# A change to a kernel

A Trainium2 kernel in raw Bass. Each change is traced through the code before it is run; then its result is given, and at the end why.

## The inputs

From the reference program:

~~~python
D_MODEL = 2048
BATCH = 1
SEQ = 512
DEPTH = 1
DEC_BATCH = 8
DEC_SEQ = 8
PAST_LEN = 1024
PAGE_SIZE = 128
N_HEADS = 8
HEAD_DIM = 64
V_DIM = 2 * HEAD_DIM
QK_COLS = N_HEADS * 2 * HEAD_DIM
ATTN_WIDTH = N_HEADS * V_DIM
Q_BLOCK = 128
SUBLN_EPS = 1e-5
MASK_VALUE = -1e30
POOL_WINDOWS = (2, 4, 8, 16)
N_POOL_GROUPS = len(POOL_WINDOWS)
POOL_WIDTH = D_MODEL // 2
POOL_GROUP_DIM = POOL_WIDTH // N_POOL_GROUPS
POOL_STATE = max(POOL_WINDOWS) - 1
N_BRANCHES = 2
GATE_COLS = N_BRANCHES * D_MODEL
IN_COLS = 2 * QK_COLS + ATTN_WIDTH + POOL_WIDTH + GATE_COLS
PEER_HEADS = 8
PEER_KEYS = 128
PEER_EXPERTS = PEER_KEYS * PEER_KEYS
PEER_HALF = 128
PEER_QDIM = 2 * PEER_HALF
PEER_TOPK = 16
PEER_BLOCK = 128
NORM_EPS = 1e-6
kernel_name = "diffattn_pool_peer_hybrid_step"
~~~

The reference program's inputs, by name, type and shape:

~~~text
x_prompt: float32 [1, 512, 2048]
x_sample: float32 [8, 8, 2048]
cache_k: float32 [1, 80, 128, 8, 2, 64]
cache_v: float32 [1, 80, 128, 8, 128]
state_pool: float32 [1, 8, 15, 1024]
page_table: int32 [8, 8]
norm1_g: float32 [1, 2048]
w_in: float32 [1, 2048, 8192]
b_gate: float32 [1, 4096]
lambda_q1: float32 [1, 64]
lambda_k1: float32 [1, 64]
lambda_q2: float32 [1, 64]
lambda_k2: float32 [1, 64]
subln_g: float32 [1, 128]
w_attn_branch: float32 [1, 1024, 2048]
pool_w: float32 [1, 4, 256, 256]
pool_scale: float32 [1, 1024]
w_pool_branch: float32 [1, 1024, 2048]
w_out: float32 [1, 2048, 2048]
norm2_g: float32 [1, 2048]
w_peer_q: float32 [1, 2048, 2048]
peer_sub_keys: float32 [1, 8, 2, 128, 128]
peer_u: float32 [1, 16384, 2048]
peer_v: float32 [1, 16384, 2048]
norm_f_g: float32 [2048]
~~~

## The kernel

This version passes the check below. Parts that the changes do not touch are left out, as marked.

~~~python
import math
import numpy as np
import concourse.bass as bass
from concourse import mybir
from contextlib import ExitStack
F = mybir.dt.float32
R = mybir.dt.float32r
I32 = mybir.dt.int32
U32 = mybir.dt.uint32
ALU = mybir.AluOpType
ACT = mybir.ActivationFunctionType
AX = mybir.AxisListType
P = 128
D = 2048
KD = D // P
SEQ, DB, DT = 512, 8, 8
NS = DB * DT
T = SEQ + NS
TH = T // 2
TB = 5
H, HD, VD = 8, 64, 128
PAGES = 8
POOLW, PSTATE = 1024, 15
WINDOWS = (2, 4, 8, 16)
PH, PK, TOPK = 8, 128, 16
# ... lines 26 to 28 left out
T_P, T_Q, T_K, T_V, T_G = 0, 8, 16, 24, 32
N_IN = 64
QUARTERS = 4
N_BR, N_OUT, N_PQ = 16, 16, 16
G_BR = N_IN
G_OUT = G_BR + N_BR
G_PQ = G_OUT + N_OUT
G_U = G_PQ + N_PQ
N_W = G_U
N_U = PK
NTOK_G = 8
SEL_TILES = 6
G_FIRST = SEL_TILES * TB
TV = 384
N_SP = T - TV
N_G = TV // NTOK_G
GB = 64
SP_BLOCKS = ((0, 32, 3), (32, 16, 43))
N_BATCH = sum(nb for _, nb, _ in SP_BLOCKS)
SP_PAIR = {pair + i * 6 // 5: first + i for first, nb, pair in SP_BLOCKS for i in range(nb)}
SP_LAST = {pair + (nb - 1) * 6 // 5: k for k, (_, nb, pair) in enumerate(SP_BLOCKS)}
N_PAIR = N_U // 2
# ... lines 51 to 59 stand in the diff
H_EARLY = PK * GB // T
COLS = 4
V_LAG = 20
# ... lines 63 to 68 left out
def hybrid_step(nc, x_prompt, x_sample, cache_k, cache_v, state_pool, page_table, norm1_g, w_in, b_gate,
# ... lines 70 to 73 left out
    with ctx:
        ctx.enter_context(nc.allow_non_contiguous_dma("columns of gains and biases"))
        BASE = (nc.sbuf_base + 63) // 64 * 64
        U = KD * T * 4
        A_ACT, A_MAIN = 0, 2 * U
        A_RING = 3 * U
        A_CONST = A_RING + 6 * KD * P * 4
        A_X = A_CONST + 4352
        class Region:
            def __init__(self, at, end):
                self.at, self.end = BASE + at, BASE + end
            def __call__(self, name, shape, dt=F):
                size = int(np.prod(shape[1:])) * 4
                t = nc.alloc_sbuf_tensor_at(name, shape, dt, offset=self.at)
                self.at += (size + 31) // 32 * 32
                assert self.at <= self.end, (name, self.at - self.end)
                return t
        END = nc.sbuf_usable_end // 32 * 32 - BASE
        r = Region(A_ACT, A_MAIN)
# ... lines 93 to 106 stand in the diff
        w_lo = [r(f"w_lo{s}", [P, KD, P], R) for s in range(2)]
        r = Region(A_CONST, A_X)
        ident = r("ident", [P, P])
        ones = r("ones", [P, P])
        masks_at = r.at - BASE
        mask_diag = r("mask_diag", [P, P])
        mask_new = r("mask_new", [P, 112])
        iota_at = r.at - BASE
        iota_f = r("iota_f", [P, P])
# ... lines 116 to 124 left out
        page_rows = r("page_rows", [P, DB * PAGES], U32)
        col_i = r("col_i", [P, 5], I32)
        col_f = r("col_f", [P, 10])
        lam_v = r("lam_v", [P, 4])
        lam_c = r("lam_c", [P, 2])
# ... lines 130 to 135 stand in the diff
        v_nat = r("v_nat", [P, TB, H * VD])
        pT = r("pT", [P, 8, T])
        k_stage = r("k_stage", [P, TB, P])
        r = Region(A_MAIN, A_RING)
        x_in = [r(f"x_in{tb}", [P, D]) for tb in range(4)]
        xt_out = [Region(A_MAIN + s * D * 4, A_RING)(f"xt_out{s}", [P, KD, P]) for s in range(2)]
# ... lines 142 to 188 left out
        iaT = r("iaT", [P, T])
        ibT = r("ibT", [P, T])
        gT = r("gT", [P, T])
# ... lines 192 to 194 left out
        q_ev = r("q_ev", [P, 2, T])
# ... lines 196 to 203 left out
        tp = r("tp", [P, PH, TOPK], U32)
        tpa = r("tpa", [P, 2, PH * TOPK], U32)
        tpf = r("tpf", [P, 2, PH * TOPK])
        oh = r("oh", [P, PH * TOPK, 16])
# ... lines 208 to 215 stand in the diff
        turned = [Region(A_MAIN + PK * GB * 4, A_RING)("turned0", [P, KD // 2, P]), Region(END - 4096, END)("turned1", [P, KD // 2, P])]
        r = Region(A_ACT, A_MAIN)
        v_hi = [r(f"v_hi{s}", [P, D], R) for s in range(4)]
        v_lo = [r(f"v_lo{s}", [P, D], R) for s in range(4)]
        r = Region(A_RING, A_CONST)
        v_raw = [r(f"v_raw{s}", [P, D]) for s in range(2)]
# ... lines 222 to 229 left out
        a_back = [r(f"a_back{s}", [P, TV]) for s in range(2)]
        g_back = [r(f"g_back{s}", [P, TV]) for s in range(2)]
        e_gate = r("e_gate", [P, N_SP])
# ... lines 233 to 243 left out
        pair = [ctx.enter_context(nc.psum_tensor(f"pair{i}", [P, 2, 512], F)) for i in range(2)]
        quad = ctx.enter_context(nc.psum_tensor("quad", [P, 4, 512], F))
        pair += [quad[:, 2 * i:2 * i + 2, :] for i in range(2)]
        def halves(n):
            return pair[n][:, :, 0:TH]
        def as_halves(t):
            return t.rearrange("p (a t) -> p a t", a=2)
        xT_dram = nc.dram_tensor("xT_dram", [KD, P, T], F).ap()
        hT_dram = nc.dram_tensor("hT_dram", [KD, P, T], F).ap()
# ... lines 253 to 263 stand in the diff
        def sem(name):
            return ctx.enter_context(nc.semaphore(name))
        const_in = sem("const_in")
# ... lines 267 to 275 left out
        hi_done, lo_done, tile_done = sem("hi_done"), sem("lo_done"), sem("tile_done")
# ... lines 277 to 282 left out
        pool_out = sem("pool_out")
# ... lines 284 to 293 left out
        NORMS = ("n1", "sub", "n2", "nf")
        sq_done, n_sqrt = ({k: sem(f"{n}_{k}") for k in NORMS} for n in ("sq_done", "n_sqrt"))
        sq_used, n_var, n_val = ({k: sem(f"{n}_{k}") for k in NORMS[1:]} for n in ("sq_used", "n_var", "n_val"))
        n_hi, n_lo = ({k: sem(f"{n}_{k}") for k in NORMS[:3]} for n in ("n_hi", "n_lo"))
        back_in = [sem(f"back_in{s}") for s in range(4)]
        merged_sum, mg_hi, mg_lo = sem("merged_sum"), sem("mg_hi"), sem("mg_lo")
        sk_in = [sem(f"sk_in{s}") for s in range(2)]
        sk_tmm, sk_tev, q_evd, sc_mm, sc_ev, top_done = (
            sem(n) for n in ("sk_tmm", "sk_tev", "q_evd", "sc_mm", "sc_ev", "top_done"))
        gx_in, gx_exp, sel_done, sel_tmm, sel_tev = (
            sem(n) for n in ("gx_in", "gx_exp", "sel_done", "sel_tmm", "sel_tev"))
        hT_saved, hT_back = [sem(f"hT_saved{s}") for s in range(2)], sem("hT_back")
        oh_v, gm_mm, gm_ev = (sem(n) for n in ("oh_v", "gm_mm", "gm_ev"))
        h_spread = sem("h_spread")
        gm_out = [sem(f"gm_out{s}") for s in range(2)]
        u_turn, u_hi, u_lo, a_done, a_gelu = (sem(n) for n in ("u_turn", "u_hi", "u_lo", "a_done", "a_gelu"))
        h_placed = [sem(f"h_placed{s}") for s in range(2)]
        a_out = [sem(f"a_out{s}") for s in range(2)]
        e_wval, e_mm, e_taken, e_turned, e_added = (sem(n) for n in ("e_wval", "e_mm", "e_taken", "e_turned", "e_added"))
        ag_in = [sem(f"ag_in{s}") for s in range(2)]
# ... lines 314 to 336 left out
        def raw_count(g):
            n = sum(1 if m < G_BR else 2 if m < G_OUT else 1 if m < G_PQ else NQ for m in range(g % 2, g + 1, 2))
            return 16 * n
        U_RAW = [raw_count(N_W - 2 + s) for s in range(2)]
        V_RAW = [U_RAW[s] + 16 * NQ * N_U // 2 for s in range(2)]
        h_mm, H_MM, h_ev, H_EV, h_saved, H_SAVED = xr_mm, TB, xr_ev, 2 * TB, pool_out, 16 * (2 + DB)
        h_in, H_IN = x_loaded[0:H_RING], 32
# ... lines 344 to 350 stand in the diff
            return [COLS * first + nb * j + b - first for j in range(COLS)], b - first
        def value_parts(n):
            return first_hi[n] if n < 2 else v_hi[n % 4], first_lo if n == 0 else v_lo[n % 4]
# ... lines 354 to 360 left out
        def page_of(n):
            bp, i = divmod(n, 2 * PAGES)
            half, i = divmod(i, PAGES)
# ... lines 364 to 377 left out
        def weight_views(i, bb):
            o = 2 * DT * bb
            if i < 4:
                half, s_ = divmod(i, 2)
# ... lines 382 to 397 left out
        def _(sp):
# ... lines 399 to 421 left out
            for g in range(2, G_U):
# ... lines 423 to 430 left out
                if T_G <= g - 3 < N_IN:
                    n = g - 3 - T_G
                    sp.wait_ge(out_act, 8 + n + 1)
                    sp.dma_start(gate_dram[n], tmp[:, n % 2, :]).then_inc(gate_out[n % 2], 16)
            def load_u(n, s):
                for q in range(NQ):
                    ds = slice(q * KD * QR, (q + 1) * KD * QR)
                    src = u_tiles[:, :, n, ds] if isinstance(n, int) else u_tiles[:, :, bass.ds(n, 1), ds].rearrange("c e a d -> c e (a d)")
                    sp.dma_start(w_raw[s][quadrant(q), :, :].rearrange("p k c -> p (k c)").rearrange("p (e d) -> p e d", e=NQ),
# ... lines 440 to 446 stand in the diff
            load_u(0, 0)
            load_u(1, 1)
# ... lines 449 to 485 stand in the diff
            sp.wait_ge(top_done, N_PQ + 3)
            for s in range(2):
                sp.wait_ge(a_out[s], 16)
                load_weights(s)
            sp.wait_ge(u_turn, 2 * N_U - 2)
            load_v(0)
            store_gelu(N_U - 3)
            sp.wait_ge(u_turn, 2 * N_U)
            load_v(1)
            store_gelu(N_U - 2)
            sp.wait_ge(u_lo, 2 * N_U)
# ... lines 497 to 516 left out
        def _(pool):
# ... lines 518 to 565 left out
            def gather(dst, cache, b, g_, s):
                n = b * PAGES + g_
                pool.indirect_dma_start(out=dst[:, :], out_offset=None, in_=cache,
                                        in_offset=bass.IndirectOffsetOnAxis(ap=page_rows[:, n:n + 1], axis=0)
# ... lines 570 to 600 left out
            for n in range(N_BR):
                if n >= 2:
                    pool.wait_ge(merged_sum, n - 1)
                pool.dma_start(back[:, n % 2, :], gate_dram[n]).then_inc(back_in[n % 2], 16)
                pool.dma_start(back[:, 2 + n % 2, :], gate_dram[KD + n]).then_inc(back_in[2 + n % 2], 16)
            for s in range(2):
                pool.wait_ge(xT_saved[s], 16 * (3 - s))
            for m in range(N_OUT):
# ... lines 609 to 612 left out
                pool.dma_start(back[:, m % 2, :], xT_dram[m]).then_inc(back_in[m % 2], 16)
            pool.wait_ge(out_dve, 24 + N_OUT)
            for t in range(N_PQ):
# ... lines 616 to 645 stand in the diff
                                            in_offset=bass.IndirectOffsetOnAxis(ap=e_row[:, t:t + 1], axis=0)
                                            ).then_inc(e_in[b % 2][j], 16)
# ... lines 648 to 653 stand in the diff
                else:
                    g.memset(e_w[b % 2][:, :, :], 0.0).then_inc(e_wval, 1)
                    pool.wait_ge(e_wval, 2 * b + 1)
                g.tensor_tensor(e_w[b % 2][:, :, c], e_act[:, at], e_gate[:, at], ALU.mult).then_inc(e_wval, 1)
            pool.wait_ge(top_done, N_PQ + 3)
            pool.wait_ge(acc_ps, KD)
            for s in range(2):
# ... lines 661 to 666 stand in the diff
            for b in range(N_BATCH):
                pool.wait_ge(e_mm, b + 1)
                if b + 2 < N_BATCH:
                    weigh(b + 2)
# ... lines 671 to 679 stand in the diff
            act.dma_start(g_row[:, :], norm1_g.broadcast_to([P, D])).then_inc(g_in, 16)
            def spread(tb):
                w = tokens(tb)
                act.wait_ge(x_loaded[tb], 16)
                a.activation(x_junk[0:w, :], x_in[tb][0:w, :], ACT.Square, accum_out=x_stat[0:w, tb:tb + 1]).then_inc(sq_done["n1"], 1)
# ... lines 685 to 687 left out
                a.activation(x_stat[0:w, TB + tb:TB + tb + 1], x_stat[0:w, tb:tb + 1], ACT.Sqrt,
                             bias=x_stat[0:w, 3 * TB:], scale=1.0 / D).then_inc(n_sqrt["n1"], 1)
# ... lines 690 to 694 left out
            def split_hi(g):
# ... lines 696 to 698 left out
                a.copy(w_hi[g % 2][:, :, :], w_raw[g % 2][:, :, :]).then_inc(hi_done, 1)
# ... lines 700 to 710 left out
            def root(key, n):
                act.wait_ge(n_var[key], n)
# ... lines 713 to 720 stand in the diff
                act.wait_ge(nat_mm, i + 1)
                if i < 8:
                    if i:
                        act.wait_ge(k_out, 32 * i)
                    dst, c = k_stage, 0
                else:
                    if i == 8:
                        act.wait_ge(pw_mm, 8)
                        act.wait_ge(pool_out, 16 * (2 + DB))
                    dst, c = v_nat, (i - 8) * P
                a.copy(dst[:, 0:4, c:c + P], pair[2][:, 0, :].rearrange("p (b c) -> p b c", c=P)).then_inc(nat_ev, 1)
                a.copy(dst[0:NS, 4, c:c + P], pair[2][0:NS, 1, 0:P]).then_inc(nat_ev, 1)
# ... lines 733 to 785 left out
            for u in range(4 * H):
# ... lines 787 to 792 left out
                for c in range(2):
                    a.activation(pp[u % 2][:, c, 0:nk], pair[3 * (u % 2)][:, c, 0:nk], ACT.Exp,
                                 bias=p_stat[:, u % 2, 2 + c:3 + c],
                                 accum_out=p_stat[:, u % 2, 4 + c:5 + c]).then_inc(pa_exp, 1)
# ... lines 797 to 822 left out
            def exponents(bp):
                act.wait_ge(sa_max, bp + 1)
                for s_ in range(2):
                    a.activation(sp_[:, s_, :], sp_[:, s_, :], ACT.Exp, bias=s_stat[:, 2 + s_:3 + s_],
                                 accum_out=s_stat[:, 4 + s_:5 + s_]).then_inc(sa_exp, 1)
# ... lines 828 to 897 left out
            for t in range(N_PQ):
# ... lines 899 to 904 left out
                a.copy(skT[:, t % 2, :], pair[2 + t % 2][:, 1, P:2 * P]).then_inc(sk_tev, 1)
# ... lines 906 to 908 left out
            def u_high(n, s, first=False):
                for i in range(2):
# ... lines 911 to 913 left out
                    a.copy(w_hi[s][:, 8 * i:8 * i + 8, :], turned[i][:, :, :]).then_inc(u_hi, 1)
            def gelu(n):
# ... lines 916 to 922 stand in the diff
                a.activation(sel[0:w, 2, :], sel[0:w, 2, :], ACT.Exp).then_inc(gx_exp, 1)
            def take_selected(tb):
                w = tokens(tb)
                act.wait_ge(sel_tmm, SEL_AT[tb] + 1)
# ... lines 927 to 944 stand in the diff
            for n in range(N_U - 1):
                u_high(n + 1, (n + 1) % 2, n == 0)
                q, i = divmod(n, SEL_TILES)
                if q < TB and i == SEL_TILES - 1:
                    gate_exp(SEL_ORDER[q])
# ... lines 950 to 956 stand in the diff
                    take_gates(group_of(n))
            def value_high(n):
# ... lines 959 to 961 left out
                a.copy(value_parts(n)[0][:, :], v_raw[n % 2][:, :]).then_inc(v_hid, 1)
            def weight_high(n):
                act.wait_ge(wx_val, n + 1)
                a.copy(weight_parts(n)[0][:, :], weighed(n)[:, :]).then_inc(wx_hid, 1)
            def take_expert_sums(k):
# ... lines 967 to 980 stand in the diff
                    value_high(2 * p + 3)
                    weight_high(2 * p + 2)
# ... lines 983 to 985 left out
            act.wait_ge(wx_val, N_U)
            for k in range(KD):
                act.wait_ge(acc_done, (N_U // 2 - 1) * KD + k + 1)
# ... lines 989 to 999 left out
        def _(dve):
            v = nc.vector
            count = [0]
            def link(*ops):
                for op in ops:
                    op.then_inc(chain, 1)
                count[0] += len(ops)
                dve.wait_ge(chain, count[0])
# ... lines 1008 to 1035 left out
            def take_x(tb):
                w = tokens(tb)
                for i in range(2):
                    dve.wait_ge(n_hi["n1"], 2 * tb + i + 1)
                    at = slice(tb * P, tb * P + w)
# ... lines 1041 to 1064 left out
            def variance(key, n, ps, width, eps):
                dve.wait_ge(sq_used[key], n)
                v.tensor_scalar(as_halves(rstd[:, :]), halves(ps), 1.0 / width, eps, ALU.mult, ALU.add).then_inc(n_var[key], 1)
            def inverse(key, n):
                dve.wait_ge(n_sqrt[key], n)
                link(v.reciprocal(rstd[:, :], rstd[:, :]))
            def norm_value(key, src, gain, c):
                if c >= 2:
                    dve.wait_ge(n_lo[key], c - 1)
# ... lines 1074 to 1081 stand in the diff
                    norm_value(key, k, gains[:, k:k + 1], k)
                    if k:
                        norm_lo(key, k - 1, k - 1)
                norm_lo(key, KD - 1, KD - 1)
# ... lines 1086 to 1121 left out
            for t in range(T_G):
# ... lines 1123 to 1138 left out
                if T_Q + 2 <= t < T_Q + 10:
                    g, part = divmod(t - T_Q - 2, 2)
# ... lines 1141 to 1192 left out
            def queries(bp):
                for bb in range(2):
                    at = SEQ + (2 * bp + bb) * DT
# ... lines 1196 to 1204 left out
            def row_maxima(bp):
                at = 48 - 16 * bp
# ... lines 1207 to 1305 left out
            def best(t):
# ... lines 1307 to 1316 left out
                op.then_inc(top_done, 1)
            for t in range(N_PQ):
                dve.wait_ge(tile_done, G_PQ + t + 1)
                if G_PQ + t + 2 < G_U:
# ... lines 1321 to 1328 stand in the diff
                if i == 0:
                    dve.wait_ge(raw_in[s], (n - s) * (8 * NQ) + (16 * NQ + U_RAW[s]))
                raw = w_raw[s][:, :, :].rearrange("p k c -> p (k c)").rearrange("p (e k r) -> p e k r", e=NQ, r=QR)
                v.transpose(turned[i][:, :, :].rearrange("p k (e c) -> p e k c", c=QR), raw[:, :, 8 * i:8 * i + 8, :]).then_inc(u_turn, 1)
            def u_low(n, s, i, last=False):
                dve.wait_ge(u_hi, n * 2 + (i + 1))
                v.tensor_sub(w_lo[s][:, 8 * i:8 * i + 8, :], turned[i][:, :, :],
                             w_hi[s][:, 8 * i:8 * i + 8, :].bitcast(F)).then_inc(u_lo, 1)
# ... lines 1337 to 1383 left out
            def expert_rows(tb):
                at = slice(tb * P, tb * P + tokens(tb))
# ... lines 1386 to 1388 left out
            for q, tb in enumerate(SEL_ORDER):
# ... lines 1390 to 1421 left out
                sel_gate_out(tb, w)
                if 1 <= q <= 2:
# ... lines 1424 to 1437 stand in the diff
                dve.wait_ge(h_spread, i + 1)
# ... lines 1439 to 1445 stand in the diff
                    u_low(n + 1, (n + 1) % 2, part, n + 1 == N_U - 1)
                    if g is not None:
                        one_hots(g, part)
# ... lines 1449 to 1455 stand in the diff
                v.tensor_sub(lo[:, :], v_raw[n % 2][:, :], hi[:, :].bitcast(F)).then_inc(v_lod, 1)
            def weigh(n):
                dve.wait_ge(ag_in[n % 2], 32 * (n // 2 + 1))
                if n >= 2:
                    dve.wait_ge(wx_lod, n - 1)
                v.tensor_tensor(weighed(n)[:, :], a_back[n % 2][:, :], g_back[n % 2][:, :], ALU.mult).then_inc(wx_val, 1)
            def weight_low(n):
                dve.wait_ge(wx_hid, n + 1)
                hi, lo = weight_parts(n)
                v.tensor_sub(lo[:, :], weighed(n)[:, :], hi[:, :].bitcast(F)).then_inc(wx_lod, 1)
            def take_sum(p, d):
                dve.wait_ge(acc_ps, p * KD + d + 1)
                v.tensor_add(main[:, d, 0:TV], bank(d), main[:, d, 0:TV]).then_inc(acc_done, 1)
            def add_expert_sums(k):
                first, nb, _ = SP_BLOCKS[k]
                at = TV + COLS * first
# ... lines 1472 to 1524 left out
        def _(pe):
            m_ = nc.tensor.matmul
            def tr(out, in_):
                n = in_.shape[0]
                return nc.tensor.transpose(out, in_, ident[0:n, 0:n])
# ... lines 1530 to 1551 left out
            def tile(whi, wlo, out, ks=range(KD), wait=None, starts=True, ends=True):
                ks = list(ks)
                for k in ks:
                    if wait:
                        wait(k)
                    for i, (w, x) in enumerate(((whi, act_hi), (whi, act_lo), (wlo, act_hi))):
                        for hf in range(2):
                            op = m_(pair[out][:, hf, 0:TH], w[:, k, :], x[:, k, hf * TH:(hf + 1) * TH],
                                    start=(starts and k == ks[0] and i == 0), stop=(ends and k == ks[-1] and i == 2))
                return op
# ... lines 1562 to 1576 left out
            def first_tiles(g, key):
                pe.wait_ge(lo_done, g + 2)
                for k in range(KD):
                    pe.wait_ge(n_lo[key], k + 1)
                    op = tile(w_hi[0], w_lo[0], 0, [k], starts=(k == 0), ends=(k == KD - 1))
                    if k == KD - 1:
                        op.then_inc(tile_done, 1)
                    if k % 2:
                        tile(w_hi[1], w_lo[1], 1, [k // 2], starts=(k == 1), ends=False)
                tile(w_hi[1], w_lo[1], 1, range(KD // 2, KD), starts=False).then_inc(tile_done, 1)
# ... lines 1587 to 1722 left out
            def turn_weights(bp, i):
# ... lines 1724 to 1727 left out
                if i < 4:
                    half, s_ = divmod(i, 2)
                    for g in range(4):
                        at = (4 * half + g) * P
# ... lines 1732 to 1818 left out
            for t in range(N_OUT):
# ... lines 1820 to 1823 left out
                tile(w_hi[g % 2], w_lo[g % 2], t % 2,
                     wait=(lambda k: pe.wait_ge(mg_lo, k + 1)) if t == 0 else None).then_inc(tile_done, 1)
            pe.wait_ge(out_dve, 24 + N_OUT)
            pe.wait_ge(sq_done["n2"], 1)
            sum_squares("n2", mtmp[:, 1, :])
            pe.wait_ge(n_var["n2"], 1)
            def key_scores(t):
                pe.wait_ge(q_evd, t + 1)
# ... lines 1832 to 1834 left out
                for tb in range(TB):
                    w = tokens(tb)
# ... lines 1837 to 1867 stand in the diff
                tr(pair[2 + t % 2][:, 1, P:2 * P], sk_raw[:, t % 2, :]).then_inc(sk_tmm, 1)
                if t:
                    key_scores(t - 1)
            key_scores(N_PQ - 1)
            def expert_tile(n, hooks):
                if n >= 2:
                    pe.wait_ge(a_gelu, n - 1)
                for k in range(KD):
                    if k % 8 == 0:
# ... lines 1877 to 1884 stand in the diff
                pe.wait_ge(h_in[i % H_RING], H_IN + 16 * (i // H_RING + 1))
                if i:
                    pe.wait_ge(dot_done, DOT + i)
                for c in range(4):
# ... lines 1889 to 1901 stand in the diff
                q = SEL_AT[tb]
                pe.wait_ge(sel_done, q + 1)
                if q:
                    pe.wait_ge(sel_tev, 3 * q)
# ... lines 1906 to 1908 left out
            def gate_matrix(g):
                pe.wait_ge(oh_v, g + 1)
                if g:
                    pe.wait_ge(gm_ev, g)
# ... lines 1913 to 1920 stand in the diff
            for n in range(N_U):
                expert_tile(n, {(3, 11)[x]: (lambda i=i: spread_h(i)) for x, i in enumerate(dots_of(n))})
# ... lines 1923 to 1936 stand in the diff
                if b and first:
                    pe.wait_ge(e_added, 2)
                for j in range(COLS):
                    pe.wait_ge(e_in[b % 2][j], 16 * (b // 2 + 1) + E_IN[b % 2][j])
# ... lines 1941 to 1998 left out
def kernel(**inputs):
# ... lines 2000 to 2005 left out
    for name in _INS:
        a = _np.ascontiguousarray(inputs[name])
        arrays[f"in_{name}_dram"] = a
        args.append(nc.dram_tensor(f"in_{name}_dram", a.shape, _mybir.dt.from_np(a.dtype), kind="ExternalInput").ap())
    for i, shape in enumerate(_OUTS):
        args.append(nc.dram_tensor(f"out_{i}_dram", shape, _mybir.dt.float32, kind="ExternalOutput").ap())
# ... lines 2012 to 2014 left out
~~~

## The check

Each version is built for the chip and then run in the instruction-level simulator with its race detector on. The run must end, and the outputs must be finite and agree with the reference within bounds. A version can fail by a data race, a semaphore race, a deadlock, NaN or inf, wrong values, a read of memory that it has not written, or a refusal by the build. The simulator fills memory that was never written with NaN and refuses most reads of bytes that still belong to an earlier tile.

## Change 1, to the kernel above

~~~diff
--- before.py
+++ after.py
@@ -51,9 +51,13 @@
 SEL_ORDER = (3, 4, 0, 1, 2)
 SEL_AT = {tb: q for q, tb in enumerate(SEL_ORDER)}
 DOT_TILE = G_FIRST + 1
-U_RING, H_RING = 3, 2
+TU = 448
+N_SU = T - TU
+N_CELL = TU - TV
+U_RING, H_RING = 2, 1
 def dots_of(n):
-    return [2 * (n - DOT_TILE) + x for x in range(2)] if 0 <= n - DOT_TILE < N_SP // 2 else []
+    n -= DOT_TILE
+    return list(range(4 * n // 3, 4 * (n + 1) // 3)) if 0 <= n < 3 * N_SU // 4 else []
 def group_of(n):
     return (n - DOT_TILE) // 2 if 0 <= n - DOT_TILE < 2 * N_G and (n - DOT_TILE) % 2 == 0 else None
 NQ, QR = 4, 32
@@ -93,14 +97,7 @@
         act_hi = r("act_hi", [P, KD, T], R)
         act_lo = r("act_lo", [P, KD, T], R)
         main = Region(A_MAIN, A_RING)("main", [P, KD, T])
-        r = Region(A_ACT, A_MAIN)
-        h2_hi = [r("h2_hi", [P, KD, TV], R)]
-        h2_lo = [r("h2_lo", [P, KD, TV], R)]
-        u_rows = [Region(r.at - BASE + i * D * 4, A_MAIN)(f"u_rows{i}", [P, D]) for i in range(U_RING)]
-        h2_hi.append(r("h2s_hi", [P, KD, N_SP], R))
-        h2_lo.append(r("h2s_lo", [P, KD, N_SP], R))
-        r = Region(A_MAIN, A_RING)
-        h_nat = [r(f"h_nat{b}", [P, 2, D]) for b in range(2)]
+        h_nat = Region(A_MAIN, A_RING)("h_nat", [P, 2, D])
         r = Region(A_RING, A_CONST)
         w_raw = [r(f"w_raw{s}", [P, KD, P]) for s in range(2)]
         w_hi = [r(f"w_hi{s}", [P, KD, P], R) for s in range(2)]
@@ -130,6 +127,7 @@
         r = Region(A_X, END)
         e_act = Region(masks_at, iota_at)("e_act", [P, N_SP])
         ones_r = Region(iota_at + P * 4, A_X)("ones_r", [2, P], R)
+        e_cell = Region(iota_at + P * 4, A_X)("e_cell", [P, N_CELL], U32)
         e_row = Region(pages_at, A_X)("e_row", [P, N_SP], U32)
         tmp = r("tmp", [P, 2, T])
         rstd = r("rstd", [P, T])
@@ -208,8 +206,9 @@
         sel = r("sel", [P, 3, PH * TOPK])
         ssum = r("ssum", [P, 2, PH])
         r = Region(x2, END)
-        one_i = [r(f"one_i{s}", [P, NTOK_G, PK]) for s in range(2)]
-        gate_j = [r(f"gate_j{s}", [P, NTOK_G, PK]) for s in range(2)]
+        one_i = r("one_i", [P, NTOK_G, PK])
+        gate_j = r("gate_j", [P, NTOK_G, PK])
+        u_rows = [r(f"u_rows{i}", [P, D]) for i in range(U_RING)]
         h_row = [r(f"h_row{s}", [2, D], R) for s in range(H_RING)]
         assert r.at - BASE <= END - 4096
         gmat = Region(A_MAIN, A_RING)("gmat", [P, PK, GB])
@@ -253,11 +252,12 @@
         pool_dram = nc.dram_tensor("pool_dram", [8, P, T], F).ap()
         gate_dram = nc.dram_tensor("gate_dram", [32, P, T], F).ap()
         gmat_dram = nc.dram_tensor("gmat_dram", [P, PK, TV], F).ap()
-        gelu_dram = nc.dram_tensor("gelu_dram", [N_U, P, TV], F).ap()
+        gelu_dram = nc.dram_tensor("gelu_dram", [N_U, P, TU], F).ap()
         ck = cache_k.rearrange("l n s h c d -> (l n s) (h c d)")
         cv = cache_v.rearrange("l n s h e -> (l n s) (h e)")
         u_tiles = peer_u.rearrange("l (e c j) d -> (l c) e j d", c=QR, j=PK)
-        h_dram = nc.dram_tensor("h_dram", [N_SP, 2, D], F).ap()
+        gelu_cells = gelu_dram.rearrange("j i t -> (j i t)").unsqueeze(1)
+        h_dram = nc.dram_tensor("h_dram", [N_SU, 2, D], F).ap()
         u_rows_dram = peer_u.rearrange("l e d -> (l e) d")
         v_rows = peer_v.rearrange("l e d -> (l e) d")
         v_tiles = peer_v.rearrange("l (i j) d -> (l i) j d", j=PK)
@@ -344,7 +344,8 @@
         dot_done, DOT = x_scaled, 2 * TB
         u_row_in, e_in = kp_in[0:U_RING], (vp_in, kp_in)
         U_IN = 16 * DB * PAGES // K_RING
-        E_IN = [[U_IN] * COLS, [U_IN + 16 * (N_SP // U_RING) * (j < U_RING) for j in range(COLS)]]
+        E_IN = [[U_IN] * COLS, [U_IN + 16 * (N_SU // U_RING) * (j < U_RING) for j in range(COLS)]]
+        CELLS_IN = [16 * (2 + 8 + (8 if s < 2 else 0)) for s in range(4)]
         def batch_tokens(b):
             k = 0 if b < SP_BLOCKS[1][0] else 1
             first, nb, _ = SP_BLOCKS[k]
@@ -440,7 +441,7 @@
                                  src).then_inc(raw_in[s], 16)
             def store_gelu(n):
                 sp.wait_ge(a_gelu, n + 1)
-                sp.dma_start(gelu_dram[n], tmp[:, n % 2, 0:TV]).then_inc(a_out[n % 2], 16)
+                sp.dma_start(gelu_dram[n], tmp[:, n % 2, 0:TU]).then_inc(a_out[n % 2], 16)
             def load_h(i):
                 sp.dma_start(h_row[i % H_RING][:, :].bitcast(F), h_dram[i]).then_inc(h_in[i % H_RING], 16)
             sp.wait_ge(lo_done, N_W)
@@ -449,37 +450,48 @@
             for n in range(2, 4):
                 sp.wait_ge(u_turn, 2 * (n - 1))
                 load_u(n, n % 2)
+            def load_h_after(i):
+                if i + H_RING < N_SU:
+                    sp.wait_ge(h_spread, i + 1)
+                    load_h(i + H_RING)
+            def store_gates(m, piece):
+                t = slice(m % 2 * GB // 2, (m % 2 + 1) * GB // 2)
+                j = slice(piece * PK // 4, (piece + 1) * PK // 4)
+                sp.wait_ge(gm_ev, 4 * (m + 1))
+                sp.dma_start(gmat_dram[:, j, m * GB // 2:(m + 1) * GB // 2], gmat[:, j, t]).then_inc(gm_out[m % 2], 16)
             for n in range(N_U - 4):
                 if n:
                     store_gelu(n - 1)
                 if n == DOT_TILE:
-                    sp.wait_ge(h_saved, H_SAVED + 32)
+                    sp.wait_ge(h_saved, H_SAVED + 16)
                     sp.wait_ge(sel_tev, 3 * TB)
                     for i in range(H_RING):
                         load_h(i)
                 for i in dots_of(n)[0:1]:
-                    if i + H_RING < N_SP:
-                        sp.wait_ge(h_spread, i + 1)
-                        load_h(i + H_RING)
+                    load_h_after(i)
                 sp.wait_ge(u_turn, 2 * (n + 3))
                 load_u(n + 4, n % 2)
                 for i in dots_of(n)[1:2]:
-                    if i + H_RING < N_SP:
-                        sp.wait_ge(h_spread, i + 1)
-                        load_h(i + H_RING)
+                    load_h_after(i)
+                m, piece = divmod(n - DOT_TILE - 8, 8)
+                if 0 <= m and piece % 2 == 0:
+                    store_gates(m, piece // 2)
             for n in range(N_U - 4, N_U - 2):
                 store_gelu(n - 1)
                 for i in dots_of(n):
-                    if i + H_RING < N_SP:
-                        sp.wait_ge(h_spread, i + 1)
-                        load_h(i + H_RING)
+                    load_h_after(i)
+                m, piece = divmod(n - DOT_TILE - 8, 8)
+                if piece % 2 == 0:
+                    store_gates(m, piece // 2)
+            for piece in range(4):
+                store_gates(11, piece)
             def load_v(n):
                 sp.dma_start(v_raw[n % 2][:, :], v_tiles[:, n, :]).then_inc(raw_in[n % 2], 16)
             def load_weights(n):
-                sp.dma_start(a_back[n % 2][:, :], gelu_dram[n]).then_inc(ag_in[n % 2], 16)
+                sp.dma_start(a_back[n % 2][:, :], gelu_dram[n][:, 0:TV]).then_inc(ag_in[n % 2], 16)
                 sp.dma_start(g_back[n % 2][:, :], gmat_dram[:, n, :]).then_inc(ag_in[n % 2], 16)
             for s in range(2):
-                sp.wait_ge(gm_out[s], 32 * (TV // GB))
+                sp.wait_ge(gm_out[s], 64 * (TV // GB))
             for s in range(2):
                 sp.wait_ge(hT_saved[s], 16 * N_OUT // 2)
             sp.dma_start(main[:, 0:H_EARLY, :], hT_dram[0:H_EARLY].rearrange("k p t -> p k t")).then_inc(hT_back, 16)
@@ -616,30 +628,28 @@
                 if t >= 2:
                     pool.wait_ge(sk_tmm, t - 1)
                 pool.dma_start(sk_raw[:, t % 2, :], peer_sub_keys[0, t // 2, t % 2]).then_inc(sk_in[t % 2], 16)
-            for b, w in enumerate((P, N_SP - P)):
-                pool.wait_ge(h_ev, H_EV + 4 * (b + 1))
-                pool.dma_start(h_dram[b * P:b * P + w], h_nat[b][0:w, :, :]).then_inc(h_saved, 16)
+            pool.wait_ge(h_ev, H_EV + 4)
+            pool.dma_start(h_dram, h_nat[:, :, :]).then_inc(h_saved, 16)
             def gather_u(i):
-                if i in (0, P):
-                    pool.wait_ge(top_done, N_PQ + 1 + i // P)
+                if i in (0, TV + P - TU):
+                    pool.wait_ge(top_done, N_PQ + (1 if i == 0 else 2))
+                at = N_CELL + i
                 pool.indirect_dma_start(out=u_rows[i % U_RING][:, :], out_offset=None, in_=u_rows_dram,
-                                        in_offset=bass.IndirectOffsetOnAxis(ap=e_row[:, i:i + 1], axis=0)
+                                        in_offset=bass.IndirectOffsetOnAxis(ap=e_row[:, at:at + 1], axis=0)
                                         ).then_inc(u_row_in[i % U_RING], 16)
-            def store_gates(b, half):
-                t = slice(half * GB // 2, (half + 1) * GB // 2)
-                to = slice(b * GB + half * GB // 2, b * GB + (half + 1) * GB // 2)
-                pool.wait_ge(gm_ev, (2 * b + half + 1) * (GB // 2 // NTOK_G))
-                for j in range(0, PK, PK // 2):
-                    pool.dma_start(gmat_dram[:, j:j + PK // 2, to], gmat[:, j:j + PK // 2, t]).then_inc(gm_out[half], 16)
+            pool.wait_ge(sel_tev, 3 * TB)
             for i in range(U_RING):
                 gather_u(i)
-            for n in range(DOT_TILE, N_U):
-                for i in dots_of(n):
-                    if i + U_RING < N_SP:
-                        pool.wait_ge(dot_done, DOT + i + 1)
-                        gather_u(i + U_RING)
-                if group_of(n - 1) is not None and group_of(n - 1) % 4 == 3:
-                    store_gates(*divmod(group_of(n - 1) // 4, 2))
+            for i in range(N_SU - U_RING):
+                pool.wait_ge(dot_done, DOT + i + 1)
+                gather_u(i + U_RING)
+            def gather_cells(b):
+                for t in batch_tokens(b)[0]:
+                    if t >= N_CELL:
+                        break
+                    pool.indirect_dma_start(out=e_act[:, t:t + 1], out_offset=None, in_=gelu_cells,
+                                            in_offset=bass.IndirectOffsetOnAxis(ap=e_cell[:, t:t + 1], axis=0)
+                                            ).then_inc(back_in[b % 4], 16)
             def gather_rows(b):
                 for j, t in enumerate(batch_tokens(b)[0]):
                     pool.indirect_dma_start(out=e_rows[b % 2 * COLS + j][:, :], out_offset=None, in_=v_rows,
@@ -648,6 +658,8 @@
             def weigh(b):
                 ts_, c = batch_tokens(b)
                 at = slice(ts_[0], ts_[-1] + 1, ts_[1] - ts_[0])
+                if b < SP_BLOCKS[1][0]:
+                    pool.wait_ge(back_in[b % 4], CELLS_IN[b % 4] + 32 * (b // 4 + 1))
                 if b >= 2:
                     _, last = batch_tokens(b - 2)
                     g.memset(e_w[b % 2][:, :, last], 0.0).then_inc(e_wval, 1)
@@ -661,6 +673,8 @@
                 pool.wait_ge(a_out[s], 16 * N_U // 2)
             for b in range(2):
                 gather_rows(b)
+            for b in range(4):
+                gather_cells(b)
             pool.wait_ge(a_gelu, N_U + 1)
             for b in range(2):
                 weigh(b)
@@ -671,9 +685,11 @@
                     if b + 2 == SP_BLOCKS[0][1] + 1:
                         pool.wait_ge(e_turned, 2)
                     gather_rows(b + 2)
+                if b + 4 < N_BATCH:
+                    gather_cells(b + 4)
             pool.wait_ge(k_out, 32 * H)
             pool.wait_ge(v_out, 32)
-            pool.wait_ge(pool_out, 16 * (2 + DB) + 32)
+            pool.wait_ge(pool_out, 16 * (2 + DB) + 16)
         @block.scalar
         def _(act):
             a = nc.scalar
@@ -713,8 +729,7 @@
                 a.activation(rstd[:, :], rstd[:, :], ACT.Sqrt).then_inc(n_sqrt[key], 1)
             def norm_hi(key, dst, c):
                 act.wait_ge(n_val[key], c + 1)
-                a.copy(h2_hi[0][:, dst, :], tmp[:, c % 2, 0:TV])
-                a.copy(h2_hi[1][:, dst, :], tmp[:, c % 2, TV:T]).then_inc(n_hi[key], 1)
+                a.copy(act_hi[:, dst, :], tmp[:, c % 2, :]).then_inc(n_hi[key], 1)
             act.wait_ge(lam_dots, 1)
             a.activation(lam_v[:, 2:4], lam_v[:, 0:2], ACT.Exp).then_inc(lam_exp, 1)
             def take_rows(i):
@@ -916,7 +931,7 @@
                 act.wait_ge(a_done, n + 1)
                 if n >= 2:
                     act.wait_ge(a_out[n % 2], 16 * (n // 2))
-                a.activation(tmp[:, n % 2, 0:TV], pair[0][:, n % 2, 0:TV], ACT.Gelu).then_inc(a_gelu, 1)
+                a.activation(tmp[:, n % 2, 0:TU], pair[0][:, n % 2, 0:TU], ACT.Gelu).then_inc(a_gelu, 1)
             def gate_exp(tb):
                 w = tokens(tb)
                 act.wait_ge(gx_in, SEL_AT[tb] + 1)
@@ -927,18 +942,17 @@
                 for i, dst in enumerate((iaT, ibT, gT)):
                     a.copy(dst[:, tb * P:tb * P + w], pair[1][:, 0, i * P:i * P + w]).then_inc(sel_tev, 1)
             def take_h(r):
-                b, x, half = r // 4, r // 2 % 2, r % 2
-                w = (P, N_SP - P)[b]
+                x, half = divmod(r, 2)
                 act.wait_ge(h_mm, H_MM + r + 1)
-                a.copy(h_nat[b][0:w, x, :].rearrange("t (q k r) -> t k q r", q=NQ, r=QR)[:, 8 * half:8 * half + 8, :, :],
-                       pair[2 + r % 2][0:w, :, :].rearrange("t a (k q r) -> t (a k) q r", q=NQ, r=QR)).then_inc(h_ev, 1)
+                a.copy(h_nat[:, x, :].rearrange("t (q k r) -> t k q r", q=NQ, r=QR)[:, 8 * half:8 * half + 8, :, :],
+                       pair[2 + r % 2][:, :, :].rearrange("t a (k q r) -> t (a k) q r", q=NQ, r=QR)).then_inc(h_ev, 1)
             def take_gates(g):
                 t0 = g % (GB // NTOK_G) * NTOK_G
                 act.wait_ge(gm_mm, g + 1)
                 if g == 0:
-                    act.wait_ge(h_saved, H_SAVED + 32)
+                    act.wait_ge(h_saved, H_SAVED + 16)
                 if g % 4 == 0 and g >= 8:
-                    act.wait_ge(gm_out[g // 4 % 2], 32 * (g // 8))
+                    act.wait_ge(gm_out[g // 4 % 2], 64 * (g // 8))
                 a.copy(gmat[:, :, t0:t0 + NTOK_G].rearrange("p j (a t) -> p j a t", a=2),
                        pair[1][:, :, :].rearrange("p a (t j) -> p j a t", j=PK)).then_inc(gm_ev, 1)
             u_high(0, 0, True)
@@ -950,7 +964,7 @@
                 gelu(n)
                 if 1 <= q <= TB and i == (1 if q < TB else 0):
                     take_selected(SEL_ORDER[q - 1])
-                if n < 4:
+                if n < 2:
                     take_h(2 * n)
                     take_h(2 * n + 1)
                 if group_of(n) is not None:
@@ -967,14 +981,14 @@
                 act.wait_ge(e_mm, sum(nb for _, nb, _ in SP_BLOCKS[0:k + 1]))
                 for i in range(2):
                     a.copy(e_rows[7][:, i * D // 2:(i + 1) * D // 2], pair[2 + i][:, :, :].rearrange("p a c -> p (a c)")).then_inc(e_taken, 1)
-            act.wait_ge(h_spread, N_SP)
+            act.wait_ge(h_spread, N_SU)
             weight_high(0)
             weight_high(1)
             value_high(0)
             value_high(1)
             gelu(N_U - 1)
-            act.wait_ge(dot_done, DOT + N_SP)
-            a.activation(e_act[:, :], e_act[:, :], ACT.Gelu).then_inc(a_gelu, 1)
+            act.wait_ge(dot_done, DOT + N_SU)
+            a.activation(e_act[:, N_CELL:], e_act[:, N_CELL:], ACT.Gelu).then_inc(a_gelu, 1)
             for p in range(N_PAIR):
                 if p + 1 < N_PAIR:
                     value_high(2 * p + 2)
@@ -1074,8 +1088,7 @@
                 v.scalar_tensor_tensor(tmp[:, c % 2, :], main[:, src, :], gain, rstd[:, :], ALU.mult, ALU.mult).then_inc(n_val[key], 1)
             def norm_lo(key, dst, c):
                 dve.wait_ge(n_hi[key], c + 1)
-                v.tensor_sub(h2_lo[0][:, dst, :], tmp[:, c % 2, 0:TV], h2_hi[0][:, dst, :].bitcast(F))
-                v.tensor_sub(h2_lo[1][:, dst, :], tmp[:, c % 2, TV:T], h2_hi[1][:, dst, :].bitcast(F)).then_inc(n_lo[key], 1)
+                v.tensor_sub(act_lo[:, dst, :], tmp[:, c % 2, :], act_hi[:, dst, :].bitcast(F)).then_inc(n_lo[key], 1)
             def norm_all(key, gains):
                 inverse(key, 1)
                 for k in range(KD):
@@ -1321,8 +1334,7 @@
                     split_lo(G_PQ + t + 2)
                 if t >= 2:
                     dve.wait_ge(sc_mm, t - 1)
-                v.tensor_copy(q_ev[:, t % 2, 0:TV], pair[t % 2][:, 0, 0:TV])
-                v.tensor_copy(q_ev[:, t % 2, TV:T], pair[t % 2][:, 1, 0:N_SP]).then_inc(q_evd, 1)
+                v.tensor_copy(as_halves(q_ev[:, t % 2, :]), halves(t % 2)).then_inc(q_evd, 1)
                 if 0 < t < N_PQ - 1:
                     best(t - 1)
             def turn(n, s, i):
@@ -1424,14 +1436,14 @@
                     expert_rows(SEL_ORDER[q - 1])
             def one_hots(g, part):
                 if part == 0:
-                    if g >= 2:
-                        dve.wait_ge(gm_mm, g - 1)
-                    if g == 0:
+                    if g:
+                        dve.wait_ge(gm_mm, g)
+                    else:
                         dve.wait_ge(sel_tev, 3 * TB)
                 for n in range(part * 4, part * 4 + 4):
                     t = g * NTOK_G + n
-                    v.tensor_scalar(one_i[g % 2][:, n, :], iota_f[:, :], iaT[:, t:t + 1], None, ALU.is_equal)
-                    op = v.tensor_scalar(gate_j[g % 2][:, n, :], iota_f[:, :], ibT[:, t:t + 1], gT[:, t:t + 1], ALU.is_equal, ALU.mult)
+                    v.tensor_scalar(one_i[:, n, :], iota_f[:, :], iaT[:, t:t + 1], None, ALU.is_equal)
+                    op = v.tensor_scalar(gate_j[:, n, :], iota_f[:, :], ibT[:, t:t + 1], gT[:, t:t + 1], ALU.is_equal, ALU.mult)
                 if part == 1:
                     op.then_inc(oh_v, 1)
             def dot(i):
@@ -1439,7 +1451,7 @@
                 dve.wait_ge(u_row_in[i % U_RING], U_IN + 16 * (i // U_RING + 1))
                 v.tensor_tensor_reduce(out=u_rows[i % U_RING][:, :], in0=quad[:, :, :].rearrange("p a c -> p (a c)"),
                                        in1=u_rows[i % U_RING][:, :], scale=1.0, scalar=0.0, op0=ALU.mult, op1=ALU.add,
-                                       accum_out=e_act[:, i:i + 1]).then_inc(dot_done, 1)
+                                       accum_out=e_act[:, N_CELL + i:N_CELL + i + 1]).then_inc(dot_done, 1)
             for n in range(G_FIRST, N_U - 1):
                 g = group_of(n)
                 for part in range(2):
@@ -1449,7 +1461,12 @@
                     for i in dots_of(n)[part:part + 1]:
                         dot(i)
             dve.wait_ge(gm_mm, N_G)
-            v.tensor_copy(e_gate[:, :], gT[:, TV:T]).then_inc(top_done, 1)
+            cell, col = iaT[:, 0:N_CELL], iaT[:, N_CELL:2 * N_CELL]
+            link(v.scalar_tensor_tensor(cell, ibT[:, TV:TU], float(P), iaT[:, TV:TU], ALU.mult, ALU.add),
+                 v.tensor_scalar_add(col, iota_f[:, 0:N_CELL], float(TV)),
+                 v.tensor_copy(e_gate[:, :], gT[:, TV:T]))
+            dve.wait_ge(h_spread, N_SU)
+            v.scalar_tensor_tensor(e_cell[:, :], cell, float(TU), col, ALU.mult, ALU.add).then_inc(top_done, 1)
             def value_low(n):
                 dve.wait_ge(v_hid, n + 1)
                 hi, lo = value_parts(n)
@@ -1837,31 +1854,13 @@
                     op = m_(pair[2 + t % 2][0:w, tb // 4, (tb % 4) * P:(tb % 4 + 1) * P],
                             q_ev[:, t % 2, tb * P:tb * P + w], skT[:, t % 2, :], start=True, stop=True)
                 op.then_inc(sc_mm, 1)
-            def query_part(t, k, starts, ends):
-                for i, (w, x) in enumerate(((w_hi, h2_hi), (w_hi, h2_lo), (w_lo, h2_hi))):
-                    for part, nt in enumerate((TV, N_SP)):
-                        op = m_(pair[t % 2][:, part, 0:nt], w[t % 2][:, k, :], x[part][:, k, :],
-                                start=(starts and i == 0), stop=(ends and i == 2))
-                return op
-            pe.wait_ge(lo_done, G_PQ + 2)
-            for k in range(KD):
-                pe.wait_ge(n_lo["n2"], k + 1)
-                op = query_part(0, k, k == 0, k == KD - 1)
-                if k == KD - 1:
-                    op.then_inc(tile_done, 1)
-                if k % 2:
-                    query_part(1, k // 2, k == 1, False)
-            for k in range(KD // 2, KD):
-                op = query_part(1, k, False, k == KD - 1)
-            op.then_inc(tile_done, 1)
+            first_tiles(G_PQ, "n2")
             for t in range(N_PQ):
                 g = G_PQ + t
                 if t >= 2:
                     pe.wait_ge(lo_done, g + 1)
                     pe.wait_ge(q_evd, t - 1)
-                    for k in range(KD):
-                        op = query_part(t, k, k == 0, k == KD - 1)
-                    op.then_inc(tile_done, 1)
+                    tile(w_hi[g % 2], w_lo[g % 2], t % 2).then_inc(tile_done, 1)
                 pe.wait_ge(sk_in[t % 2], 16 * (t // 2 + 1))
                 if t >= 2:
                     pe.wait_ge(sc_ev, 2 * (t - 1))
@@ -1877,8 +1876,8 @@
                         pe.wait_ge(u_lo, n * 2 + 1 + k // 8)
                     if k in hooks:
                         hooks[k]()
-                    for i, (w, x) in enumerate(((w_hi, h2_hi), (w_hi, h2_lo), (w_lo, h2_hi))):
-                        op = m_(pair[0][:, n % 2, 0:TV], w[n % 2][:, k, :], x[0][:, k, :],
+                    for i, (w, x) in enumerate(((w_hi, act_hi), (w_hi, act_lo), (w_lo, act_hi))):
+                        op = m_(pair[0][:, n % 2, 0:TU], w[n % 2][:, k, :], x[:, k, 0:TU],
                                 start=(k == 0 and i == 0), stop=(k == KD - 1 and i == 2))
                 op.then_inc(a_done, 1)
             def spread_h(i):
@@ -1889,13 +1888,12 @@
                     op = m_(quad[:, c, :], ones_r[:, :], h_row[i % H_RING][:, c * 512:(c + 1) * 512], start=True, stop=True)
                 op.then_inc(h_spread, 1)
             def turn_h(r):
-                b, x, half = r // 4, r // 2 % 2, r % 2
-                w = (P, N_SP - P)[b]
+                x, half = divmod(r, 2)
                 if r >= 2:
                     pe.wait_ge(h_ev, H_EV + r - 1)
                 for k in range(8):
-                    op = tr(pair[2 + r % 2][0:w, k // 4, k % 4 * P:(k % 4 + 1) * P],
-                            (h2_hi, h2_lo)[x][1][:, 8 * half + k, b * P:b * P + w].bitcast(F))
+                    op = tr(pair[2 + r % 2][:, k // 4, k % 4 * P:(k % 4 + 1) * P],
+                            (act_hi, act_lo)[x][:, 8 * half + k, TU:T].bitcast(F))
                 op.then_inc(h_mm, 1)
             def turn_selected(tb):
                 w = tokens(tb)
@@ -1913,8 +1911,8 @@
                 else:
                     pe.wait_ge(sel_tev, 3 * TB)
                 for n in range(NTOK_G):
-                    op = m_(pair[1][:, n // 4, n % 4 * PK:(n % 4 + 1) * PK], one_i[g % 2][:, n, :],
-                            gate_j[g % 2][:, n, :], start=True, stop=True)
+                    op = m_(pair[1][:, n // 4, n % 4 * PK:(n % 4 + 1) * PK], one_i[:, n, :],
+                            gate_j[:, n, :], start=True, stop=True)
                 op.then_inc(gm_mm, 1)
             pe.wait_ge(sc_ev, 2 * N_PQ)
             pe.wait_ge(q_evd, N_PQ)
@@ -1923,14 +1921,14 @@
                 q, i = divmod(n, SEL_TILES)
                 if 1 <= q <= TB and i == (1 if q < TB else 0):
                     turn_selected(SEL_ORDER[q - 1])
-                if n < 4:
+                if n < 2:
                     turn_h(2 * n)
                     turn_h(2 * n + 1)
                 if group_of(n) is not None:
                     gate_matrix(group_of(n))
             pe.wait_ge(a_gelu, N_U - 1)
             pe.wait_ge(gm_ev, N_G)
-            pe.wait_ge(dot_done, DOT + N_SP)
+            pe.wait_ge(dot_done, DOT + N_SU)
             def expert_sums(b):
                 pe.wait_ge(e_wval, b * 2 + 2)
                 first = b in (x[0] for x in SP_BLOCKS)
~~~

### Trace

1. Hunks in order.
- Constants: TU=448, N_SU=128, N_CELL=64; U_RING 3→2, H_RING 2→1; `dots_of` spreads 4 dots over 3 tiles.
- Buffers: h2_*/u_rows in A_ACT dropped, single `h_nat`; `e_cell` over `ones_r`; one_i/gate_j single; u_rows moved to x2.
- DRAM: gelu_dram widened to TU, `gelu_cells` view, h_dram [128,2,D].
- Counts: E_IN by N_SU, new CELLS_IN on back_in.
- SP: store_gelu width, `load_h_after`, `store_gates` moved here in quarters, gm_out 64 per block.
- Pool: one h store, gather_u loop, gather_cells, extra wait in weigh.
- ACT: norm_hi into act_hi, gelu width, take_h, take_gates, partial e_act gelu.
- DVE: norm_lo, q_ev copy, one_hots, dot column, cell index arithmetic.
- PE: first_tiles/tile for queries, expert_tile width, turn_h, gate_matrix.

2. `dots_of`. With n'=n-31, dots are range(4n'//3, 4(n'+1)//3). Tile 31: [0]; 32: [1]; 33: [2,3]; 34: [4]. Tile 123 (n'=92): 368//3=122 to 372//3=124, so [122,123]. Tile 124: [124]. Tile 125 (n'=94): 376//3=125 to 380//3=126, so [125]. Tile 126 (n'=95): 126 to 384//3=128, so [126,127]. All 128 dots fall on tiles 31..126, at most two per tile, which fits the hooks `(3, 11)[x]` and DVE parts 0 and 1.

3. Space at x2. Before: four 4096-byte buffers plus two 8192-byte h_rows = 32768. After: 4096+4096+2*8192+8192 = 32768. The end is unchanged, so the assert holds. gmat (32768) plus turned0 (4096) still equals U=36864; h_nat (16384) fits inside gmat's range. e_cell (256 bytes) fits where ones_r (512) did.

4. u_rows now lie over x2 memory of selection time. Could the first gather land on live data? `pool.wait_ge(sel_tev, 3 * TB)` stands before gather_u(0), and sel_tev=15 follows sel_done of the last block through turn_selected and take_selected. `gather_u` also waits top_done N_PQ+1, and N_PQ+2 at i=384+128-448=64, where column 64+64=128 begins block 4. Reuse of a slot waits `DOT + i + 1`, so ring 2 is ordered.

5. gmat stores on SP. m,piece=divmod(n-39,8). n=39: m=0, piece 0, wait gm_ev 4; groups 0..3 sit on tiles 31,33,35,37, already taken. Pieces of m=0 go at 39,41,43,45; take_gates(8) at tile 47 waits gm_out[0]≥64, exactly four DMAs. take_gates(44) at tile 119 waits gm_out[1]≥64*5; m=9 is stored at 111..117. m=10 goes at 119,121,123,125, and m=11 after the loops. Final count 64*6=384 equals `64 * (TV // GB)`. This closes.

6. Single one_i/gate_j. `dve.wait_ge(gm_mm, g)` before writing group g means group g-1 was consumed; gate_matrix(g) waits oh_v g+1. Group g-1 ran two tiles earlier, so no cycle arises.

7. Cells. gelu_dram index is (j*128+i)*448+t. DVE forms ib*128+ia, times 448, plus 384+column. The largest value is below 128*128*448=7340032, under 2^24, so fp32 (the Trainium skill's VectorE page: exact only below 2^24) is exact. cell and col use iaT columns 0..127, dead after gm_mm N_G; source columns 384..447 do not overlap. `link` waits before they are read back. e_cell overwrites ones_r after h_spread≥128, when all spreads are finished.

8. Cell gathers: batch b<32 has tokens b, 32+b, 64+b, 96+b, so two gathers and +32. weigh waits CELLS_IN+32*(b//4+1); gather_cells(b+4) is issued after weigh(b+2), therefore after weigh(b). The second block begins at 128 and breaks at once. back_in's earlier total is 8+8 or 8 from the printed loops plus 2 from omitted lines; the 2 cannot be confirmed. All gelu stores are waited on by `a_out[s], 16 * N_U // 2`.

9. h_row ring. PE waits `H_IN + 16 * (i // H_RING + 1)`, with H_RING=1: dot i needs i+1 loads. Who issues them? SP issues load_h(0) at n==31, then `load_h_after(i)` issues load_h(i+1) after h_spread i+1.
- Trip n=31: h 1 after spread 0. Trip 32: h 2. Trip 33: `[0:1]` gives i=2, loads h 3 before the u_turn wait, which serves hook k=11 of the same tile; `[1:2]` gives i=3, loads h 4 after load_u.
- Does the u_turn wait of trip 33 block it? It needs tile 35 turned, by DVE iteration 33 part 1, which needs only dot 2 beforehand. No cycle there.

10. Last trips of that ring. The first loop is `range(N_U - 4)`, n up to 123: i=122 and 123 load h 123 and h 124. The second loop is `range(N_U - 4, N_U - 2)`, n=124,125: i=124 loads h 125, i=125 loads h 126. Tile 126 has dots 126 and 127, yet no SP trip has n=126. Loads issued are 0..126, which is 127. Is load_h(127) issued later? The diff hunk runs without gap from the loops through store_gates(11, ...), the gm_out and hT_saved waits and the main load; next printed is `sp.wait_ge(top_done, N_PQ + 3)`. No load_h lies between. In the old code, ring 2 let i=189 load h 191, so stopping at tile 125 was enough; ring 1 reaches one row less ahead.

11. Consequence. PE in tile 126, k=11, runs spread_h(127): `pe.wait_ge(h_in[0], 32 + 16*128)`. The count reaches 32+16*127. h_spread stops at 127. DVE dot(127) waits h_spread 128, so DVE never reaches the e_cell write and top_done stays below N_PQ+3. SP waits on top_done N_PQ+3; any load in the omitted SP tail lies behind that wait and cannot help. Pool waits for dot 127 work through top_done, and ACT waits `h_spread, N_SU` or earlier for tile 126's gelu. The cycle is closed on every schedule. Could x_loaded[0] carry more than 32 beforehand? H_IN is the constant of the passing code for the same semaphore, and its earlier users are unchanged.

12. Remaining places. Query tiles use pair halves of 288 and `as_halves(q_ev)` matches; expert_tile(0) writes pair[0] after `q_evd, N_PQ`. 448 fp32 fit one bank. turn_h transposes 448..575 over 128 partitions, four rounds, and h_ev +4 agrees; h_saved +16 agrees at SP, ACT and the Pool tail. E_IN: 128/2=64 gathers per slot for j<2 agrees. Placement of first_hi/first_lo against the moved u_rows is in omitted lines; ACT and DVE reach those writes only after h_spread 128, which never comes.

13. Weighing: the missing load of h row 127 is certain, and no race was found ahead of it in the printed lines. The forecast is a hang near the end of the expert tiles, with PE stuck on h_in at spread 127.

Verdict before the run: it deadlocks (chance of passing: 3 in 100).

### Result

The version deadlocked.

~~~text
DeadlockException: Deadlock detected!
simulate(): machine quiescent with 5 timeline(s) still parked — deadlock:
  Core 0: PE is stuck at I-38432 (EventSemaphore, just before kernel.py:1888): x_loaded0 (Sem106) is 2064 and must be >= 2080. Everything found on this core that adds to it has run; SP I-1819 (DMACopy, kernel.py:446) is the last in program order.
  Core 0: DVE is stuck at I-13270 (EventSemaphore, just before kernel.py:1452): h_spread (Sem225) is 127 and must be >= 128. PE I-38436 (Matmult, kernel.py:1888) would add 1, but comes 4 instructions after I-38432, where PE is stuck.
  Core 0: SP is stuck at I-1836 (EventSemaphore, just before kernel.py:491): top_done (Sem213) is 18 and must be >= 19. DVE I-13278 (TensorScalarPtr, kernel.py:1469) would add 1, but comes 7 instructions after I-13270, where DVE is stuck.
  Core 0: ACT is stuck at I-7392 (EventSemaphore, just before kernel.py:934): a_done (Sem231) is 126 and must be >= 127. PE I-38451 (Matmult, kernel.py:1880) would add 1, but comes 19 instructions after I-38432, where PE is stuck; 1 more instruction would add to it.
  Core 0: PL is stuck at I-3751 (EventSemaphore, just before kernel.py:655): top_done (Sem213) is 18 and must be >= 19. DVE I-13278 (TensorScalarPtr, kernel.py:1469) would add 1, but comes 7 instructions after I-13270, where DVE is stuck.
~~~

## Trying a fix

Steps 10 and 11 found this. PE is stuck in `spread_h(127)`: x_loaded0 is 2064 = 32 + 16*127 and must be 2080 = 32 + 16*128; SP's last adding load has run. With `H_RING` 1, a repair must serve `dots_of(126)` before SP's top_done wait.

~~~diff
--- before.py
+++ after.py
@@ -484,4 +484,6 @@
                 if piece % 2 == 0:
                     store_gates(m, piece // 2)
+            for i in dots_of(N_U - 2):
+                load_h_after(i)
             for piece in range(4):
                 store_gates(11, piece)
~~~

`load_h_after(126)` waits for `h_spread` 127 and issues row 127, the missing 16; for dot 127 the helper issues nothing. Spread 126 needs only row 126, dot 125 and the turned weights of tile 126, all served earlier, so the new wait closes no cycle. The gate and gather counts end right. The remaining risk lies in code not reached before: the cell indices, the two omitted increments in `CELLS_IN`, and the placement of late buffers over `u_rows`. Chance of passing: 77 in 100.

The patched version passed the check.

The run confirms that one more load lets the check pass; the patched version was not run on a chip. The patch cures the fault and keeps the whole change. It puts the four stores of `store_gates(11, piece)` behind `h_spread` 127 on the SP queue; the loop could equally stand after them. The forecast's "needs only" is false: `expert_tile(126)` also waits for `a_gelu` 125, and DVE's `u_low` for ACT's `u_hi`.

## Why change 1 failed

The rule comes from the code: a wait for a count above the sum of all increments that can ever be issued never ends. Before the change the ring of 2 protected these lines. It looked two rows ahead, so at tile 125 dot 189 loaded row 191, the last. A chip would hang too (not run); the Trainium skill's page on debugging hangs lists unsatisfiable semaphore waits as a cause.

The trace in hindsight. The forecast was right. Step 10 decided it by counting the loads, and step 11 reached the exact stuck wait. Step 11 speaks of a closed cycle, but the message says that every load found to add to x_loaded0 has run: the wait of PE has no supplier left, and the other engines wait behind it. Step 9's "needs only dot 2" is too narrow: before that point DVE's `u_low` also waits for `u_hi`, and `one_hots(1, 0)` for `gm_mm` 1. Step 9 rested on left-out lines for when DVE turns tile 35, step 8 for the 2 in `CELLS_IN`, and step 12 left the placement of `first_hi` open. The result settles that nothing blocked the run before spread 127, so the single-buffer one-hots and the gate stores that precede it made no earlier deadlock. The patched version, which differs only by the added load and the wait before it, shows that the check finds no fault in the cell gathers or the placement.

To carry over. When the depth of a prefetch ring changes, or the loop that issues its loads, count all the loads that are issued against the consumer's final wait, above all where that loop stops before the consumer's last trip.
